# A change to a kernel

A Trainium2 kernel in raw Bass. Each change is traced through the code before it is run; then its result is given, and at the end why.

## The inputs

From the reference program:

~~~python
D_MODEL = 2048
BATCH = 1
SEQ = 128
DEPTH = 2
DEC_BATCH = 1
DEC_SEQ = 128
PAST_LEN = 128
GRID_W = 64
HEAD_DIM = 64
BLK = 128
A_HEADS = 8
A_KV_HEADS = 2
A_GROUP = A_HEADS // A_KV_HEADS
WIN = 128
DIFF_HEADS = 4
DIFF_V_DIM = 2 * HEAD_DIM
NA_HEADS = 8
NA_ROWS = 8
NA_COLS = 16
F_GROUPS = 4
F_GROUP_W = 128
N_BRANCH = 4
BR_W = A_HEADS * HEAD_DIM
IN_W = A_HEADS * HEAD_DIM + 2 * A_KV_HEADS * HEAD_DIM + 2 * DIFF_HEADS * 2 * HEAD_DIM + DIFF_HEADS * DIFF_V_DIM + 3 * NA_HEADS * HEAD_DIM + F_GROUPS * F_GROUP_W
N_GROUPS = 4
EXP_PER_GROUP = 4
N_EXPERTS = N_GROUPS * EXP_PER_GROUP
TOP_K = 2
D_EXPERT = 256
ROPE_BASE = 10000.0
EPS = 1e-6
NEG = -1e30
kernel_name = 'hybrid_diffusion_prefix_trunk_step'
F32 = jnp.float32
_drawn_inputs = setup_inputs
def setup_inputs(seed: int = 0) -> dict:
    key = jax.random.key(seed)
    ks = iter(jax.random.split(key, 40))
    def nrm(shape, scale=1.0):
        return jax.random.normal(next(ks), shape, F32) * scale
    D = D_MODEL
    return {
        'x_prompt': nrm((BATCH, SEQ, D)),
        'x_sample': nrm((DEC_BATCH, DEC_SEQ, D)),
        'cache_attn_k': nrm((DEC_BATCH, DEPTH, PAST_LEN, A_KV_HEADS, HEAD_DIM)),
        'cache_attn_v': nrm((DEC_BATCH, DEPTH, PAST_LEN, A_KV_HEADS, HEAD_DIM)),
        'cache_diff_k': nrm((DEC_BATCH, DEPTH, PAST_LEN, DIFF_HEADS, 2, HEAD_DIM)),
        'cache_diff_v': nrm((DEC_BATCH, DEPTH, PAST_LEN, DIFF_HEADS, DIFF_V_DIM)),
        'cache_na_k': nrm((DEC_BATCH, DEPTH, PAST_LEN, NA_HEADS, HEAD_DIM)),
        'cache_na_v': nrm((DEC_BATCH, DEPTH, PAST_LEN, NA_HEADS, HEAD_DIM)),
        'c': nrm((DEC_BATCH, D)),
        'c_ctx': nrm((D,)),
        'w_mod': nrm((DEPTH, D, 6 * D), D ** -0.5),
        'b_mod': nrm((DEPTH, 6 * D), 0.01),
        'norm1_g': 1.0 + nrm((DEPTH, D), 0.05),
        'w_in': nrm((DEPTH, D, IN_W), D ** -0.5),
        'attn_sink': nrm((DEPTH, A_HEADS)),
        'diff_lambda': nrm((DEPTH, 4, HEAD_DIM), 0.1),
        'diff_sub_g': 1.0 + nrm((DEPTH, DIFF_V_DIM), 0.05),
        'na_rpb': nrm((DEPTH, NA_HEADS, 2 * NA_ROWS - 1, 2 * NA_COLS - 1), 0.1),
        'w_branch': nrm((DEPTH, N_BRANCH, BR_W, D), BR_W ** -0.5),
        'w_gate': nrm((DEPTH, D, N_BRANCH * D), D ** -0.5),
        'b_gate': nrm((DEPTH, N_BRANCH * D), 0.01),
        'w_out': nrm((DEPTH, D, D), D ** -0.5),
        'norm2_g': 1.0 + nrm((DEPTH, D), 0.05),
        'w_router_group': nrm((DEPTH, D, N_GROUPS), D ** -0.5),
        'b_router_group': nrm((DEPTH, N_GROUPS), 0.01),
        'w_router_expert': nrm((DEPTH, D, N_EXPERTS), D ** -0.5),
        'b_router_expert': nrm((DEPTH, N_EXPERTS), 0.01),
        'w_exp_gate': nrm((DEPTH, N_EXPERTS, D, D_EXPERT), D ** -0.5),
        'w_exp_up': nrm((DEPTH, N_EXPERTS, D, D_EXPERT), D ** -0.5),
        'w_exp_down': nrm((DEPTH, N_EXPERTS, D_EXPERT, D), D_EXPERT ** -0.5),
        'final_g': 1.0 + nrm((D,), 0.05),
    }
def setup_inputs(seed=0):
    import zlib
    import numpy as np
    out = dict(_drawn_inputs(seed))
    spreads = {}
    factors = {'b_gate': 3.48,
     'b_router_group': 3.093,
     'attn_sink': 8.0,
     'na_rpb': 2.879,
     'b_router_expert': 3.01}
    for name, (base, spread) in spreads.items():
        noise = np.random.default_rng([zlib.crc32(name.encode()), seed]).standard_normal(out[name].shape)
        drawn = base * np.exp(spread * noise) if base else spread * noise
        out[name] = __import__('jax').numpy.asarray(drawn.astype(out[name].dtype))
    for name, factor in factors.items():
        out[name] = (out[name] * factor).astype(out[name].dtype)
    return out
~~~

## The kernel

This version passes the check below. Parts that the changes do not touch are left out, as marked.

~~~python
import math
from contextlib import ExitStack
import numpy as np
import concourse.bass as bass
from concourse import mybir
F32 = mybir.dt.float32
F32R = mybir.dt.float32r
U32 = mybir.dt.uint32
I32 = mybir.dt.int32
ALU = mybir.AluOpType
ACT = mybir.ActivationFunctionType
AX = mybir.AxisListType
P = 128
TILES = 2
PROMPT, SAMPLE = 0, 1
COLS = 512
KB = 4
# ... lines 18 to 20 left out
HALF = 2
HALVES = KB // HALF
HD = 64
EPS = 1e-6
GRID_W = 64
NA_ROWS, NA_COLS = 8, 16
PAD_W = 128
def need(engine, semaphore, count):
    if not (isinstance(count, int) and count <= 0):
        engine.wait_ge(semaphore, count)
class Cursor:
    def __init__(self):
        self.at = {}
        self.loop = None
        self.first = False
    def next(self, name):
        k = self.at.get(name, 0)
        self.at[name] = k + 1
        if self.loop is None:
            return k
        register, first, start, rates = self.loop
        return (register - first) * rates.get(name, 0) + k
    def done(self, name):
        k = self.next(name)
        self.at[name] -= 1
        return k
# ... lines 47 to 68 left out
def shape_constants():
# ... lines 70 to 77 left out
    ident = np.eye(P, dtype=np.float32)
    back = t // GRID_W * GRID_W + GRID_W - 1 - t % GRID_W
# ... lines 80 to 97 left out
    places, at = {}, 0
# ... lines 99 to 102 left out
def trunk(nc, io, places, sizes):
    D = io["x_prompt"].shape[2]
    DEPTH = io["attn_sink"].shape[0]
    NK = D // P
    NE, DE, IN_W = sizes
    NCH = D // COLS
    MODS = 6 * D // COLS
    UPC = NK // KB
    FIRST = 2 * D // COLS
    def mod_stage(l, stage):
        spans = {"fourier": [(l, MODS - 4, MODS - 3)], "attention": [(l, MODS - 3, MODS)]}
        if l + 1 < DEPTH:
            spans = {"fourier": [(l, MODS - 4, MODS - 2)], "attention": [(l, MODS - 2, MODS), (l + 1, 0, 4)],
                     "norm": [(l + 1, 4, FIRST)]}
        return [(m, c) for m, a, b in spans.get(stage, []) for c in range(a, b)]
# ... lines 118 to 120 left out
    STORES = 1 + 2 * NCH
    STAGES = ("fourier", "attention", "norm", "turn back")
    MOD_ORDER = [(0, c) for c in range(FIRST)] + [m for l in range(DEPTH) for s in STAGES for m in mod_stage(l, s)]
    A_H, B_H, C_H = 8, 4, 8
    AQ, AK, AV, BQ, BK, BV, CQ, CK, CV, FF = 0, 512, 640, 768, 1280, 1792, 2304, 2816, 3328, 3840
    IN_CHUNKS = IN_W // COLS
    IN_REST = IN_W - IN_CHUNKS * COLS
    GROUP_N = 4
# ... lines 129 to 134 stand in the diff
    with ExitStack() as ctx:
        spot = [(nc.sbuf_base + 31) // 32 * 32]
        def place(name, shape, dtype=F32, at=None):
            size = 4 * int(np.prod(shape[1:]))
            where = spot[0] if at is None else at
            t = nc.alloc_sbuf_tensor_at(name, shape, dtype, offset=where)
            if at is None:
                spot[0] += (size + 31) // 32 * 32
            return t
# ... lines 144 to 148 left out
        in_high = place("in_high", [P, NK, TILES, P], F32R)
        in_low = place("in_low", [P, NK, TILES, P], F32R)
        by_slot = place("by_slot", [P, NK, 2 * P], at=spot[0] - 32768)
        by_token_t = place("by_token_t", [P, NK, TILES, P], at=spot[0] - 16384)
        win_high = place("win_high", [P, NK, P], F32R, at=spot[0] - 16384)
        win_low = place("win_low", [P, NK, P], F32R, at=spot[0] - 8192)
        region = spot[0]
# ... lines 156 to 163 left out
        gate_mod_w = [place(f"gate_mod_w{i}", [P, KB, COLS], at=a) for i, a in enumerate((region + 32768, mix + 8192))]
        gate_mod_acc = place("gate_mod_acc", [P, 2, 2, COLS], at=mix)
        spot[0] += 4 * TILES * D
        hid_high = place("hid_high", [P, NE * 2, TILES, P], F32R, at=region)
        hid_low = place("hid_low", [P, NE * 2, TILES, P], F32R, at=region + 4 * NE * 2 * TILES * P)
        gate_row = place("gate_row", [P, TILES, D], at=mix)
        mixer_row = place("mixer_row", [P, TILES, D], at=region + 40960)
        merged_t_high = place("merged_t_high", [P, KB, TILES, P], F32R, at=region + 57344)
# ... lines 172 to 178 stand in the diff
        ones_at = spot[0] - 8192
        sig = place("sig", [P, TILES, COLS], at=spot[0] - 8192)
# ... lines 181 to 194 left out
        mod = place("mod", [P, 2, MODS * 4, 2])
        gains = place("gains", [P, 2 * DEPTH, NK])
        scale_t = place("scale_t", [P, NK, TILES])
# ... lines 198 to 219 left out
        sum_sq, rstd = small[:, 0:2], small[:, 2:4]
# ... lines 221 to 233 left out
        ident, mirror, mask = constant("ident"), constant("mirror"), constant("mask")
        fourier = constant("fourier")
        one = constant("which")[:, 1:2]
# ... lines 237 to 242 stand in the diff
        raw_in = [sem(f"raw_in{i}") for i in range(RAW_SLOTS)]
        high_ready, unit_used = sem("high_ready"), sem("unit_used")
        low_ready = [sem(f"low_ready{i}") for i in range(RAW_SLOTS)]
        chunk_read, gate_ready = sem("chunk_read"), sem("gate_ready")
        mod_in = [sem(f"mod_in{i}") for i in range(MOD_SLOTS)]
        dense_in = [sem(f"dense_in{i}") for i in range(2)]
        dense_used, dense_summed, dense_stored = sem("dense_used"), sem("dense_summed"), sem("dense_stored")
        mod_used, mod_copied, mod_turned, mod_stored = sem("mod_used"), sem("mod_copied"), sem("mod_turned"), sem("mod_stored")
        hid_turned, hid_high_ready, hid_stored = sem("hid_turned"), sem("hid_high_ready"), sem("hid_stored")
        start_in, start_turned, cond_sig, cond_ready = sem("start_in"), sem("start_turned"), sem("cond_sig"), sem("cond_ready")
# ... lines 253 to 258 stand in the diff
        cache_a_in, cache_bc_in, hankel_in, lam_in_s, router_in = sem("cache_a_in"), sem("cache_bc_in"), sem("hankel_in"), sem("lam_in_s"), sem("router_in")
        lam_sum_ready, lam_exp_ready = sem("lam_sum_ready"), sem("lam_exp_ready")
        hankel_ready = sem("hankel_ready")
        f_first, f_copied, f_second = sem("f_first"), sem("f_copied"), sem("f_second")
        qk_turned, qk_ready = sem("qk_turned"), sem("qk_ready")
        scored, top_ready, exp_ready, weights_ready = sem("scored"), sem("top_ready"), sem("exp_ready"), sem("weights_ready")
        p_turned, p_ready, pv_done, out_high, out_low = sem("p_turned"), sem("p_ready"), sem("pv_done"), sem("out_high"), sem("out_low")
        sub_squares, sub_mean, sub_root, sub_ready, sub_turned = sem("sub_squares"), sem("sub_mean"), sem("sub_root"), sem("sub_ready"), sem("sub_turned")
        row_cols_ready, rows_turned, rows_copied, rows_out, rows_in = sem("row_cols_ready"), sem("rows_turned"), sem("rows_copied"), sem("rows_out"), sem("rows_in")
        merged_turned, merged_high, merged_low = sem("merged_turned"), sem("merged_high"), sem("merged_low")
        routed, route_top, route_exp, comb_ready = sem("routed"), sem("route_top"), sem("route_exp"), sem("comb_ready")
        ones_ready = sem("ones_ready")
        final_in, gain_applied, prompt_scaled, sample_scaled = sem("final_in"), sem("gain_applied"), sem("prompt_scaled"), sem("sample_scaled")
        out_stored, cache_stored = sem("out_stored"), sem("cache_stored")
        x_ready = sem("x_ready")
        numbers_in, keys_ready, keys_spread, sort_ready = sem("numbers_in"), sem("keys_ready"), sem("keys_spread"), sem("sort_ready")
        unsort_turned, unsort_ready, comb_sorted = sem("unsort_turned"), sem("unsort_ready"), sem("comb_sorted")
        back_turned, back_copied = sem("back_turned"), sem("back_copied")
        sort_summed, slots_high, slots_low = sem("sort_summed"), sem("slots_high"), sem("slots_low")
        slots_kept = sem("slots_kept")
        windows_ready, window_high, window_low = sem("windows_ready"), sem("window_high"), sem("window_low")
        out_sorted_high, out_back, added = sem("out_sorted_high"), sem("out_back"), sem("added")
# ... lines 281 to 310 left out
        def _(sp):
# ... lines 312 to 459 left out
            for h in range(2):
                cols = slice(h * D // 2, (h + 1) * D // 2)
# ... lines 462 to 467 left out
        def _(act):
# ... lines 469 to 489 left out
            def split_early(half):
                if half == 0:
                    act.wait_ge(raw_in[at.parity("unit", RAW_SLOTS)], at.done(f"in{at.parity('unit', RAW_SLOTS)}") * 16 + 16)
                slot, part, u = at.parity("unit", RAW_SLOTS), at.parity("unit", SPLIT_SLOTS), at.done("unit")
                act.wait_ge(unit_used, (u - SPLIT_SLOTS) * HALVES + half + 1)
                ks = slice(half * HALF, (half + 1) * HALF)
                act.activation(high_w[:, part, ks, :], raw_w[:, slot, ks, :], ACT.Copy).then_inc(high_ready, 1)
                if half == HALVES - 1:
                    at.next("unit")
                    at.next(f"in{slot}")
            def mods_done():
                act.wait_ge(mod_used, mods_done.units)
            mods_done.units = UPC * FIRST
            def sum_squares(part):
                cols = slice((part + 1) * COLS if part else 0, (part + 2) * COLS)
                for t in range(TILES):
                    act.activation(square[:, t, cols], x[:, t, cols], ACT.Square, accum_out=parts_sq[:, t, part:part + 1]).then_inc(squares, 1)
            def modulate_quarter(l, g):
                act.wait_ge(scales_ready, KB * l + g + 1)
                for t in range(TILES):
# ... lines 510 to 512 left out
                    for k in range(KB):
                        kk = g * KB + k
                        done = act.activation(full[:, t, k * P:(k + 1) * P], turn_banks[t][:, k * P:(k + 1) * P], ACT.Identity,
                                              bias=mod[:, l, kk, t:t + 1], scale=scale_t[:, kk, t:t + 1])
# ... lines 517 to 525 left out
            for l in range(DEPTH):
# ... lines 527 to 588 left out
                def copy_qk(j):
# ... lines 590 to 592 left out
                    for i in range(TURNS[j]):
                        n = min(4, n_blocks(b, t) - 4 * i)
                        act.wait_ge(qk_turned, at.next("qk") + 1)
                        act.activation(qk_t[:, j % 2, 4 * i:4 * i + n, :],
                                       turn_banks[i % 2][:, 0:n * P].rearrange("p (k n) -> p k n", n=P), ACT.Copy,
                                       scale=HD ** -0.5 if i == 0 else 1.0).then_inc(qk_ready, 1)
                def exps(G):
# ... lines 600 to 606 left out
                    for r in range(4):
                        bank, c = score_row(G, r, t)
                        k = 4 * (G % 2) + r
                        done = act.activation(e_buf[:, G % 2, r * w:(r + 1) * w], bank[:, c:c + w], ACT.Exp,
                                              bias=neg_top[:, k:k + 1], accum_out=esum[:, k:k + 1])
# ... lines 612 to 667 left out
                def gates(n):
                    for b in range(4):
                        for j in range(UPC):
                            if b == 0 and j == 2:
# ... lines 672 to 674 left out
                                act.activation(bg_split[:, :], bg_raw[:, :], ACT.Copy).then_inc(bg_high, 1)
# ... lines 676 to 689 left out
                def merged_copies():
                    for t in range(TILES):
                        act.wait_ge(merged_turned, at.next("merged") + 1)
                        act.activation(merged_t_high[:, :, t, :], turn_banks[t][:, :].rearrange("p (k n) -> p k n", n=P), ACT.Copy).then_inc(merged_high, 1)
# ... lines 694 to 697 left out
                at.rounds(act, NCH, gates, W_OUT_SLOTS | {"chunk": NCH, "merged": TILES})
# ... lines 699 to 702 left out
                split_high()
                at.at["chunk"] += NCH
# ... lines 705 to 733 stand in the diff
                    for h in range(2):
                        act.activation(unsort[:, 2 * h:2 * h + 2, :, :].rearrange("p g t n -> p (g t n)"), turn_banks[h][:, :], ACT.Copy).then_inc(unsort_ready, 1)
                    act.activation(unsort_rest[:, :, :].rearrange("p t n -> p (t n)"), mod_bank[:, 0:TILES * P], ACT.Copy).then_inc(unsort_ready, 1)
                def gate_values(pair, after):
                    act.wait_ge(unit_used, (at.done("unit") - after) * HALVES)
                    need(act, chunk_read, at.done("chunk") - 1)
# ... lines 740 to 742 left out
                def hid_copy(e):
                    act.wait_ge(hid_turned, at.next("hid") + 1)
                    act.activation(hid_high[:, :, :, :].rearrange("p k t n -> p (k t n)")[:, bass.ds(e * 512, 512)],
                                   turn_banks[hid_copy.bank][:, :], ACT.Copy).then_inc(hid_high_ready, 1)
                def window_piece(j, first):
                    at.next("window")
                    if first is not None:
                        act.wait_ge(unit_used, (at.done("unit") - UPC + 1) * HALVES)
                        ks = slice(j * KB, (j + 1) * KB)
                        act.activation(win_high[:, ks, :], by_slot[:, ks, bass.ds(first, P)], ACT.Copy).then_inc(window_high, 1)
# ... lines 753 to 809 left out
            for h in range(2):
                cols = slice(h * D // 2, (h + 1) * D // 2)
                act.wait_ge(gain_applied, 1)
                act.activation(gained[:, SAMPLE, cols], gained[:, SAMPLE, cols], ACT.Copy,
                               scale=rstd[:, SAMPLE:SAMPLE + 1]).then_inc(sample_scaled, 1)
        @block.vector
        def _(dve):
# ... lines 817 to 850 left out
            def split_early(half):
                slot, part, u = at.parity("unit", RAW_SLOTS), at.parity("unit", SPLIT_SLOTS), at.done("unit")
                dve.wait_ge(high_ready, u * HALVES + half + 1)
                ks = slice(half * HALF, (half + 1) * HALF)
                dve.tensor_tensor(low_w[:, part, ks, :], raw_w[:, slot, ks, :], high_w[:, part, ks, :].bitcast(F32),
                                  ALU.subtract).then_inc(low_ready[slot], 1)
                if half == HALVES - 1:
                    at.next("unit")
# ... lines 859 to 863 left out
            def mod_store(layer, c):
# ... lines 865 to 867 left out
                dve.tensor_tensor(own, own, mod_bank[:, 0:8].rearrange("p (k w) -> p k w", w=2), ALU.add).then_inc(mod_stored, 1)
            def mod_step(units):
                for unit in range(max(units, 1)):
                    if at.done("mod_store") < at.done("mod_copy"):
                        mod_store(*MOD_ORDER[at.done("mod_store")])
                    if units:
                        at.at["mod_unit"] = at.done("mod_unit") + 1
                    if at.done("mod_unit") // UPC > at.done("mod_copy"):
                        mod_copy()
            def root_mean_square():
# ... lines 878 to 881 left out
                dve.tensor_scalar(sum_sq, sum_sq, 1.0 / D, EPS, ALU.mult, ALU.add).then_inc(mean_ready, 1)
                dve.wait_ge(root_ready, n + 1)
# ... lines 884 to 887 left out
            def scaled_quarters():
                for g in range(KB):
                    for t in range(TILES):
                        cols = slice(g * COLS, (g + 1) * COLS)
                        dve.tensor_scalar(normed[:, t, cols], x[:, t, cols], rstd[:, t:t + 1], None, ALU.mult).then_inc(quarter_scaled, 1)
            def low_quarter(l, g):
                for t in range(TILES):
                    dve.wait_ge(norm_high, 2 * KB * l + TILES * g + t + 1)
# ... lines 896 to 923 stand in the diff
            dve.tensor_copy(mod[:, :, :, :].rearrange("p l k w -> p (l k) w"),
                            mod_bank[:, 32:32 + DEPTH * MODS * 4].unsqueeze(2).broadcast_to([P, DEPTH * MODS * 4, 2]))
            dve.tensor_copy(gains[:, :, :].rearrange("p l k -> p (l k)"), mod_bank[:, 224:224 + 4 * NK])
            dve.tensor_tensor(cond[:, :, 0:2].rearrange("p k w -> p w k"),
                              mod_bank[:, 0:2 * NK].rearrange("p (w k) -> p w k", w=2),
                              sig[:, 0, 0:2 * NK].rearrange("p (w k) -> p w k", w=2), ALU.mult).then_inc(cond_ready, 1)
# ... lines 930 to 942 left out
            for l in range(DEPTH):
# ... lines 944 to 948 left out
                def w_in_pair(i):
                    unit_rows(i)
                    for d in range(DENSE):
                        slot = at.parity("dense", 2)
                        def products(k):
# ... lines 954 to 1017 left out
                def tops(G):
# ... lines 1019 to 1021 left out
                    for h in range(2):
                        bank, _ = score_row(G, h, t)
# ... lines 1024 to 1084 left out
                def merge(pair, b, n, after):
# ... lines 1086 to 1091 left out
                    cols = bass.ds(n * COLS, COLS)
# ... lines 1093 to 1102 left out
                def add_to_x(m, after):
# ... lines 1104 to 1107 left out
                    cols = slice(m * COLS, (m + 1) * COLS)
# ... lines 1109 to 1117 left out
                def unit_products(e, u):
                    c, j = e // UPC, e % UPC
                    slot = e % 2
                    def products(h):
# ... lines 1122 to 1175 left out
                gate_mod_store(1, NCH - 1)
# ... lines 1177 to 1179 left out
                add_to_x(1, 2)
                add_to_x(2, 1)
# ... lines 1182 to 1190 stand in the diff
                dve.drain()
                def best(cols):
                    for t in range(TILES):
                        dve.max(picked[:, t, :], route[:, t, cols])
                    dve.drain()
                    for t in range(TILES):
                        dve.max_index(picked_at[:, t, :], picked[:, t, :], route[:, t, cols])
# ... lines 1198 to 1200 left out
                dve.tensor_scalar(route[:, :, 41:42], picked[:, :, 0:1], -1.0, None, ALU.mult).then_inc(route_top, 1)
# ... lines 1202 to 1257 left out
                for t in range(TILES):
                    dve.tensor_scalar(comb[:, t, :], constant("which"), route[:, t, 44:45], route[:, t, 46:47], ALU.is_equal, ALU.mult)
                    dve.tensor_scalar(route[:, t, 48:64], constant("which"), route[:, t, 45:46], route[:, t, 47:48], ALU.is_equal, ALU.mult)
                dve.drain()
                dve.tensor_tensor(comb[:, :, :], comb[:, :, :], route[:, :, 48:64], ALU.add).then_inc(comb_ready, 1)
                for t in range(TILES):
# ... lines 1264 to 1277 stand in the diff
                    dve.tensor_copy(comb[:, :, :].rearrange("p t e -> p (t e)"), banks[4][:, 0:TILES * NE])
                    dve.drain()
                def hidden(pair, e):
                    n = at.next("hidden")
                    dve.wait_ge(gate_ready, n + 1)
                    need(dve, hid_turned, n)
# ... lines 1284 to 1287 left out
                def hid_rest(e, bank):
                    dve.wait_ge(hid_high_ready, at.next("hid") + 1)
                    cols = bass.ds(e * 512, 512)
# ... lines 1291 to 1341 left out
                def add_back(n, out):
                    dve.drain()
                    dve.wait_ge(out_back, at.next("add_back") * GROUP_N + GROUP_N)
                    cols = bass.ds(n * COLS, COLS)
# ... lines 1346 to 1376 left out
            for h in range(2):
                cols = slice(h * D // 2, (h + 1) * D // 2)
                dve.tensor_scalar(gained[:, PROMPT, cols], gained[:, PROMPT, cols], rstd[:, PROMPT:PROMPT + 1], None, ALU.mult).then_inc(prompt_scaled, 1)
        @block.tensor
        def _(pe):
            at = Cursor()
            def chunk(highs, lows, first_block, blocks, width=COLS, bias=None, before=None):
                pair = at.parity("chunk", 2)
                need(pe, chunk_read, at.next("chunk") - 1)
                for j in range(blocks // KB):
# ... lines 1387 to 1391 left out
                    for k in range(KB):
                        if k % HALF == 0:
                            pe.wait_ge(low_ready[slot], u * HALVES + k // HALF + 1)
                        kk = first_block + j * KB + k
# ... lines 1396 to 1406 left out
            def mod_units(units):
# ... lines 1408 to 1422 left out
            def mod_step(units):
                for unit in range(max(units, 1)):
                    if at.done("mod_unit") // UPC > at.done("mod_turn"):
                        mod_turn()
                    if units:
                        mod_units(1)
            def dense_sums(out, acc, chunks, count):
                need(pe, dense_stored, at.next("dense_sum") - 1)
# ... lines 1431 to 1434 left out
                            i = (d * 4 + k) * 2 + w
                            done = pe.matmul(out[:, i:i + 1], acc[:, d, w, k * P:(k + 1) * P], one, start=True, stop=True)
# ... lines 1437 to 1446 stand in the diff
                    i = 2 * KB * l + TILES * g + t
                    pe.wait_ge(quarter_scaled, i + 1)
                    need(pe, quarter_full, i - 1)
# ... lines 1450 to 1472 stand in the diff
                turn(mod_bank, 32 + l * MODS * 4, normed[0:MODS * 4, 0, (1 + l) * P:(2 + l) * P], MODS * 4)
            turn(mod_bank, 224, normed[0:4 * NK, 0, 3 * P:4 * P], 4 * NK).then_inc(start_turned, 1)
            pe.wait_ge(cond_ready, 1)
            turn_quarter(0, 0)
            for g in range(KB):
                mod_units(UPC)
# ... lines 1479 to 1481 left out
                mod_units(UPC)
                mod_turn()
# ... lines 1484 to 1489 stand in the diff
                        turn_quarter(l, j + 1)
                    pe.wait_ge(norm_low, 2 * KB * l + TILES * (j + 1))
                def w_in_pair(i):
                    for h in range(2):
                        chunk(in_high, in_low, 0, NK, before=before_unit if at.first and h == 0 else None)
                at.rounds(pe, IN_CHUNKS // 2, w_in_pair)
                chunk(in_high, in_low, 0, NK, IN_REST)
# ... lines 1497 to 1538 left out
                def scores(G):
# ... lines 1540 to 1543 left out
                    for r, (q, k, half, head) in enumerate(heads(b, g)):
                        rows = slice(half * HD, (half + 1) * HD)
                        bank, c = score_row(G, r, t)
# ... lines 1547 to 1592 left out
                def turn_normed():
                    pe.wait_ge(sub_ready, at.next("sub") + 1)
                    for h in range(B_H):
                        done = turn(banks[4], h * P, p_t[:, h, :])
                    done.then_inc(sub_turned, 1)
# ... lines 1598 to 1636 left out
                def gates(n):
                    for b in range(4):
                        chunk(in_high, in_low, 0, NK, bias=lambda pair: gate_bias(pair, b))
                        if b == 0 and not at.first:
                            pe.wait_ge(chunk_read, at.done("chunk") - 1)
# ... lines 1642 to 1647 left out
                        chunk(br_high, br_low, 4 * b, KB)
                        if b == 1 and not at.first:
                            w_out()
                        if b % 2:
                            for _ in range(UPC):
                                used = at.next("dense_done") + 1
# ... lines 1654 to 1666 stand in the diff
                    for k in range(KB):
                        done = turn(banks[i % 2], k * P, by_token_t[:, g * KB + k, t, :])
# ... lines 1669 to 1674 stand in the diff
                groups_of = ranks[:, 0:18].rearrange("p (t n) -> p t n", t=2)
                earlier = numbers[:, 2 * P:3 * P]
                pe.matmul(banks[4][:, 64:73], earlier, groups_of[:, 0, :], start=True, stop=True)
                pe.matmul(banks[4][:, 73:82], earlier, groups_of[:, 1, :], start=True, stop=False)
                pe.matmul(banks[4][:, 73:82], ones[:, :], groups_of[:, 0, :], start=False, stop=True)
# ... lines 1680 to 1692 stand in the diff
                    need(pe, slots_low, NK // 2 * l + q - 1)
                    for k in range(2):
                        for t in range(TILES):
                            kk = 2 * q + k
# ... lines 1697 to 1702 stand in the diff
                    pe.wait_ge(comb_ready, l + 1)
                    pe.wait_ge(windows_ready, l + 1)
# ... lines 1705 to 1725 left out
                def hid_turn(bank, half):
                    n = at.next("hid")
                    pe.wait_ge(chunk_read, at.done("chunk") - half)
# ... lines 1729 to 1733 left out
                def expert_chunk(turned_bank, piece, windows):
                    pair = at.parity("chunk", 2)
                    need(pe, chunk_read, at.next("chunk") - 1)
                    for j in range(UPC):
# ... lines 1738 to 1746 left out
                        for k in range(KB):
                            if k % HALF == 0:
                                pe.wait_ge(low_ready[slot], u * HALVES + k // HALF + 1)
                            kk = j * KB + k
# ... lines 1751 to 1778 left out
                def down_units(pair, g, windows):
                    for unit in (2 * g, 2 * g + 1):
# ... lines 1781 to 1783 left out
                        for k in range(KB):
                            if k % HALF == 0:
                                pe.wait_ge(low_ready[slot], u * HALVES + k // HALF + 1)
                            kk = unit * KB + k
# ... lines 1788 to 1804 left out
                def back(out, g, sorted_chunks):
# ... lines 1806 to 1809 left out
                def down_pair(i):
                    for h in range(2):
                        for g in range(GROUP_N):
                            pair = at.parity("chunk", 2)
                            need(pe, chunk_read, at.next("chunk") - 1)
                            of_windows(counts[g], lambda windows: down_units(pair, g, windows))
# ... lines 1816 to 1821 stand in the diff
            def norm_root(n):
                pool.wait_ge(mean_ready, n + 1)
                pool.tensor_tensor(rstd, sum_sq, minus_half[:, 0:TILES], ALU.pow).then_inc(root_ready, 1)
# ... lines 1825 to 1836 left out
def kernel(**inputs):
# ... lines 1838 to 1846 left out
    def units(name, w):
        k, n = w.shape[-2:]
        cols = min(COLS, n)
# ... lines 1850 to 1875 left out
~~~

## The check

Each version is built for the chip and then run in the instruction-level simulator with its race detector on. The run must end, and the outputs must be finite and agree with the reference within bounds. A version can fail by a data race, a semaphore race, a deadlock, NaN or inf, wrong values, a read of memory that it has not written, or a refusal by the build. The simulator fills memory that was never written with NaN and refuses most reads of bytes that still belong to an earlier tile.

## Change 1, to the kernel above

~~~diff
--- before.py
+++ after.py
@@ -129,6 +129,7 @@
     PER = NE // GROUP_N
     DOWN = GROUP_N * NCH
     LAYER_CHUNKS = IN_CHUNKS + 1 + (2 * 4 + NCH) * NCH + NE + DOWN
+    SORT_UNITS = (0, 0, 1, 1, 1, 1, 1, 3)
     EARLY = range(3, 3 + SPLIT_SLOTS * HALVES)
     W_OUT_SLOTS = {"unit": NCH} | {f"{n}{i}": NCH // RAW_SLOTS for n in ("in", "split") for i in range(RAW_SLOTS)}
     LAM = [0.8 - 0.6 * math.exp(-0.3 * l) for l in range(DEPTH)]
@@ -172,7 +173,10 @@
         merged_t_low = place("merged_t_low", [P, KB, TILES, P], F32R, at=region + 61440)
         normed = place("normed", [P, TILES, D], at=region + 4 * NE * 4 * TILES * P - 16384)
         square = place("square", [P, TILES, D], at=region + 16384)
-        router_raw = place("router_raw", [P, NK, 20], at=region + 32768)
+        router_flat = place("router_flat", [P, 20 * NK + 12], at=region + 32768)
+        router_raw = router_flat[:, 0:20 * NK].rearrange("p (k n) -> p k n", n=20)
+        router_parts = place("router_parts", [P, TILES, P], at=region + 34304)
+        router_fold = place("router_fold", [P, 20], at=region + 35328)
         qk_t = place("qk_t", [P, 2, 12, P], at=mix)
         hankel = place("hankel", [P, C_H, P], at=mix + 8 * 12 * P)
         e_buf = place("e_buf", [P, 2, 1024])
@@ -237,6 +241,7 @@
         fold = const[:, places["fold"][0]:places["fold"][0] + 2]
         banks = [ctx.enter_context(nc.psum_tensor(f"bank{i}", [P, 512], F32)) for i in range(8)]
         turn_banks, mod_bank = banks[5:7], banks[7]
+        norm_banks = (banks[5], banks[6], banks[2], banks[3])
         back_banks = (turn_banks, (banks[4], mod_bank))
         def sem(name):
             return ctx.enter_context(nc.semaphore(name))
@@ -253,6 +258,7 @@
         pick_in, pick_ready, vectors_in = sem("pick_in"), sem("pick_ready"), sem("vectors_in")
         bg_in, bg_clear, bg_high, bg_ready = sem("bg_in"), sem("bg_clear"), sem("bg_high"), sem("bg_ready")
         squares, mean_ready, root_ready, normed_ready = sem("squares"), sem("mean_ready"), sem("root_ready"), sem("normed_ready")
+        act_normed, act_full, parts_summed, parts_ready = sem("act_normed"), sem("act_full"), sem("parts_summed"), sem("parts_ready")
         norm_turned, norm_full, norm_high, norm_low = sem("norm_turned"), sem("norm_full"), sem("norm_high"), sem("norm_low")
         quarter_scaled, quarter_turned, quarter_full, scales_ready = sem("quarter_scaled"), sem("quarter_turned"), sem("quarter_full"), sem("scales_ready")
         roped = sem("roped")
@@ -705,29 +711,46 @@
                 for part in range(3):
                     act.wait_ge(chunk_read, at.done("chunk") - 2 + part)
                     sum_squares(part)
+                act.wait_ge(root_ready, 2 * l + 2)
+                for g in (2, 3):
+                    cols = slice(g * COLS, (g + 1) * COLS)
+                    act.activation(normed[:, SAMPLE, cols], x[:, SAMPLE, cols], ACT.Copy, scale=rstd[:, SAMPLE:SAMPLE + 1]).then_inc(act_normed, 1)
+                for g in range(KB):
+                    act.wait_ge(norm_turned, 2 * KB * l + 2 * g + 2)
+                    for k in range(KB):
+                        kk = g * KB + k
+                        done = act.activation(by_token_t[:, kk, SAMPLE, :], norm_banks[(2 * g + 1) % 4][:, k * P:(k + 1) * P], ACT.Identity,
+                                              bias=mod[:, l, 48 + kk, SAMPLE:SAMPLE + 1], scale=scale_t[:, kk, SAMPLE:SAMPLE + 1])
+                    done.then_inc(act_full, 1)
                 def copy_back(i):
                     act.wait_ge(back_turned, at.next("back_turned") + 1)
                     act.activation(by_token[:, i % 2, i // 2 * COLS:(i // 2 + 1) * COLS], banks[i % 2][:, :], ACT.Copy).then_inc(back_copied, 1)
-                for i in range(2):
+                for i in range(KB):
                     copy_back(i)
                 act.wait_ge(route_top, 2 * l + 1)
                 for t in range(TILES):
                     done = act.activation(route[:, t, 64:68], route[:, t, 0:4], ACT.Exp, bias=route[:, t, 41:42],
                                           accum_out=route[:, t, 42:43])
                 done.then_inc(route_exp, 1)
+                for i in range(KB, 2 * KB):
+                    copy_back(i)
                 act.wait_ge(route_top, 2 * l + 2)
                 act.activation(route[:, :, 43:44], route[:, :, 43:44], ACT.Exp).then_inc(route_exp, 1)
-                for i in range(2, 2 * KB):
-                    copy_back(i)
                 mods_done.units += UPC * len(mod_stage(l, "norm") + mod_stage(l, "turn back"))
                 for q in range(NK // 2):
                     act.wait_ge(sort_summed, NK // 2 * l + q + 1)
                     src = banks[2 + q % 2][:, :].rearrange("p (k n) -> p k n", k=2)
                     act.activation(win_high[:, 2 * q:2 * q + 2, :], src[:, :, 0:P], ACT.Copy).then_inc(slots_high, 1)
                     act.activation(by_slot[:, 2 * q:2 * q + 2, :], src, ACT.Copy).then_inc(slots_kept, 1)
+                    if mod_stage(l, "norm"):
+                        continue
                     if q == EARLY[0]:
                         mods_done()
                     if q in EARLY:
+                        split_early((q - EARLY[0]) % HALVES)
+                if mod_stage(l, "norm"):
+                    mods_done()
+                    for q in EARLY:
                         split_early((q - EARLY[0]) % HALVES)
                 def unsort_copies():
                     act.wait_ge(unsort_turned, l + 1)
@@ -896,28 +919,29 @@
                     dst = slice(g * KB, (g + 1) * KB)
                     dve.tensor_tensor(in_low[:, dst, t, :], full[:, t, :].rearrange("p (k n) -> p k n", n=P),
                                       in_high[:, dst, t, :].bitcast(F32), ALU.subtract).then_inc(norm_low, 1)
-            def norm2(l, mod_units=0):
-                shift, scale, gain = 48, 64, 2 * l + 1
+            def norm2(l):
+                dve.tensor_tensor(router_fold[:, :], ident[:, 0:20], ident[:, 32:52], ALU.add)
+                dve.memset(router_flat[:, 20 * NK:20 * NK + 12], 0.0)
+                dve.scalar_tensor_tensor(scale_t[:, :, :], mod[:, l, 64:64 + NK, :], 1.0,
+                                         gains[:, 2 * l + 1, :].unsqueeze(2).broadcast_to([P, NK, 2]), ALU.add, ALU.mult)
+                for c in (64, 96):
+                    dve.drain()
+                    dve.tensor_tensor(router_fold[:, :], router_fold[:, :], ident[:, c:c + 20], ALU.add)
                 root_mean_square()
-                dve.drain()
-                dve.scalar_tensor_tensor(scale_t[:, :, :], mod[:, l, scale:scale + NK, :], 1.0,
-                                         gains[:, gain, :].unsqueeze(2).broadcast_to([P, NK, 2]), ALU.add, ALU.mult)
-                def scaled(t):
-                    dve.tensor_scalar(normed[:, t, :], x[:, t, :], rstd[:, t:t + 1], None, ALU.mult).then_inc(normed_ready, 1)
-                scaled(0)
-                for i in range(2 * KB):
-                    t, g = i // KB, i % KB
-                    n = at.next("norm_group")
-                    dve.wait_ge(norm_turned, n + 1)
-                    dve.drain()
+                for g, t in ((0, 0), (0, 1), (1, 0), (1, 1), (2, 0), (3, 0)):
+                    cols = slice(g * COLS, (g + 1) * COLS)
+                    dve.tensor_scalar(normed[:, t, cols], x[:, t, cols], rstd[:, t:t + 1], None, ALU.mult).then_inc(normed_ready, 1)
+                for g in range(KB):
+                    dve.wait_ge(norm_turned, 2 * KB * l + 2 * g + 1)
                     for k in range(KB):
                         kk = g * KB + k
-                        done = dve.tensor_scalar(by_token_t[:, kk, t, :], turn_banks[i % 2][:, k * P:(k + 1) * P],
-                                                 scale_t[:, kk, t:t + 1], mod[:, l, shift + kk, t:t + 1], ALU.mult, ALU.add)
+                        done = dve.tensor_scalar(by_token_t[:, kk, PROMPT, :], norm_banks[2 * g % 4][:, k * P:(k + 1) * P],
+                                                 scale_t[:, kk, 0:1], mod[:, l, 48 + kk, 0:1], ALU.mult, ALU.add)
                     done.then_inc(norm_full, 1)
-                    if i == 0:
-                        scaled(1)
-                    mod_step(mod_units)
+                dve.wait_ge(parts_summed, l + 1)
+                for t in range(TILES):
+                    dve.tensor_copy(router_parts[:, t, :], banks[4 - 3 * t][:, 0:P]).then_inc(parts_ready, 1)
+                mod_step(len(mod_stage(l, "norm")) * UPC // 4)
             dve.wait_ge(cond_sig, 1)
             dve.memset(cond[:, :, :], 0.0)
             dve.drain()
@@ -1182,9 +1206,9 @@
                 add_to_x(3, 0)
                 dve.wait_ge(router_in, 32 * (l + 1))
                 dve.memset(route[:, :, 0:8], -3e38)
-                norm2(l, len(mod_stage(l, "norm")) * UPC // (2 * KB))
+                norm2(l)
                 dve.wait_ge(routed, l + 1)
-                logits = banks[4][:, 0:64].rearrange("p (t n) -> p t n", t=2)
+                logits = banks[4][:, 2 * P:2 * P + 64].rearrange("p (t n) -> p t n", t=2)
                 for a, n, c in ((0, 4, 0), (8, 16, 4)):
                     dve.tensor_tensor(route[:, :, a:a + n], logits[:, :, c:c + n],
                                       router_b[:, l, c:c + n].unsqueeze(1).broadcast_to([P, 2, n]), ALU.add)
@@ -1264,14 +1288,19 @@
                     for g in range(GROUP_N):
                         done = dve.tensor_scalar(sort_windows[:, t, g, :], numbers[:, 0:P], in_window[:, t, g:g + 1], None, ALU.is_equal)
                 done.then_inc(windows_ready, 1)
-                for _ in range(2 * KB):
-                    mod_step(len(mod_stage(l, "turn back")) * UPC // (2 * KB))
-                mod_step(0)
+                mod_step(len(mod_stage(l, "norm")) * UPC // 4)
                 for q in range(NK // 2):
                     dve.wait_ge(slots_kept, NK // 2 * l + q + 1)
                     src = banks[2 + q % 2][:, :].rearrange("p (k n) -> p k n", k=2)[:, :, 0:P]
                     dve.tensor_tensor(win_low[:, 2 * q:2 * q + 2, :], src, win_high[:, 2 * q:2 * q + 2, :].bitcast(F32), ALU.subtract).then_inc(slots_low, 1)
-                    if q in EARLY:
+                    if not mod_stage(l, "norm"):
+                        if q in EARLY:
+                            split_early((q - EARLY[0]) % HALVES)
+                    elif q:
+                        mod_step(SORT_UNITS[q])
+                if mod_stage(l, "norm"):
+                    mod_step(0)
+                    for q in EARLY:
                         split_early((q - EARLY[0]) % HALVES)
                 def comb_copy():
                     dve.wait_ge(comb_sorted, l + 1)
@@ -1437,10 +1466,15 @@
                 done.then_inc(dense_summed, 1)
             def turn(bank, col, src, width=P):
                 return pe.transpose(bank[:, col:col + width], src, ident[0:src.shape[0], 0:src.shape[0]])
-            def route_logits(i):
-                t, g = i // KB, i % KB
-                for k in range(g * KB, (g + 1) * KB):
-                    done = pe.matmul(banks[4][:, t * 32:t * 32 + 20], by_token_t[:, k, t, :], router_raw[:, k, :], start=k == 0, stop=k == NK - 1)
+            def keep_clock(bank, operand, products):
+                for _ in range(products):
+                    pe.matmul(bank[:, :], operand[:, 0:P], operand, start=True, stop=True)
+            def route_parts(i):
+                t, g = i % 2, i // 2
+                for k in range(KB):
+                    kk = g * KB + k
+                    done = pe.matmul(banks[4 - 3 * t][32 * k:32 * k + 32, 0:P], router_flat[:, 20 * kk:20 * kk + 32],
+                                     by_token_t[:, kk, t, :], start=g == 0, stop=g == KB - 1)
                 return done
             def turn_quarter(l, g):
                 for t in range(TILES):
@@ -1450,23 +1484,31 @@
                     for k in range(KB):
                         done = turn(turn_banks[t], k * P, normed[:, t, (g * KB + k) * P:(g * KB + k + 1) * P])
                     done.then_inc(quarter_turned, 1)
-            def norm2(mods=0):
+            def norm2(l, mods):
+                def turn_normed(i):
+                    t, g = i % 2, i // 2
+                    if t and g >= 2:
+                        pe.wait_ge(act_normed, 2 * l + g - 1)
+                    else:
+                        pe.wait_ge(normed_ready, 6 * l + min(i + 1, 4) + (g - 1 if g >= 2 else 0))
+                    for k in range(KB):
+                        done = turn(norm_banks[i % 4], k * P, normed[:, t, (g * KB + k) * P:(g * KB + k + 1) * P])
+                    done.then_inc(norm_turned, 1)
+                for i in range(4):
+                    turn_normed(i)
                 for i in range(2 * KB):
-                    t, g = i // KB, i % KB
-                    n = at.next("norm_group")
-                    if g == 0:
-                        pe.wait_ge(normed_ready, at.next("norm") + 1)
-                    need(pe, norm_full, n - 1)
-                    for k in range(KB):
-                        done = turn(turn_banks[i % 2], k * P, normed[:, t, (g * KB + k) * P:(g * KB + k + 1) * P])
-                    done.then_inc(norm_turned, 1)
-                    mod_step(mods)
-                    if i >= 2:
-                        route_logits(i - 2)
-                pe.wait_ge(norm_full, at.done("norm_group") - 1)
-                route_logits(2 * KB - 2)
-                pe.wait_ge(norm_full, at.done("norm_group"))
-                route_logits(2 * KB - 1).then_inc(routed, 1)
+                    pe.wait_ge(act_full if i % 2 else norm_full, KB * l + i // 2 + 1)
+                    done = route_parts(i)
+                    if i + 4 < 2 * KB:
+                        turn_normed(i + 4)
+                    elif i == 2 * KB - 1:
+                        done.then_inc(parts_summed, 1)
+                    if i % 2:
+                        mod_step(mods)
+                pe.wait_ge(parts_ready, TILES * (l + 1))
+                for t in range(TILES):
+                    done = pe.matmul(banks[4][:, 2 * P + t * 32:2 * P + t * 32 + 20], router_parts[:, t, :], router_fold[:, :], start=True, stop=True)
+                done.then_inc(routed, 1)
             pe.wait_ge(start_in, 16 * (3 + DEPTH + 2 * DEPTH))
             turn(mod_bank, 0, normed[0:2 * NK, 0, 0:P], 2 * NK)
             for l in range(DEPTH):
@@ -1484,6 +1526,8 @@
             pe.wait_ge(pick_ready, 1)
             for l in range(DEPTH):
                 if l:
+                    pe.wait_ge(added, NCH * l - 1)
+                    keep_clock(turn_banks[0], hid_low[:, 0:2, :, :].rearrange("p k t n -> p (k t n)"), 20)
                     turn_quarter(l, 0)
                 def before_unit(j):
                     if l and j + 1 < KB:
@@ -1654,13 +1698,15 @@
                         if b == 3:
                             dense_sums(mod_bank, gate_mod_acc, (1,), used)
                 at.rounds(pe, NCH, gates, {n: k for n, k in W_OUT_SLOTS.items() if n[:2] != "in"} | {"chunk": NCH, "merged": TILES})
+                keep_clock(turn_banks[0], in_high[:, 0:2, :, :].rearrange("p k t n -> p (k t n)"), 12)
                 pe.wait_ge(chunk_read, at.done("chunk"))
                 turn_merged()
                 w_out()
                 pe.wait_ge(dense_stored, STORES * (l + 1))
                 pe.wait_ge(router_in, 32 * (l + 1))
-                norm2(len(mod_stage(l, "norm")) * UPC // (2 * KB))
-                mod_step(0)
+                keep_clock(turn_banks[0], in_high[:, 0:2, :, :].rearrange("p k t n -> p (k t n)"), 24)
+                mods = len(mod_stage(l, "norm")) * UPC // 16
+                norm2(l, mods)
                 def turn_back(i):
                     t, g = i % 2, i // 2
                     need(pe, back_copied, 2 * KB * l + i - 1)
@@ -1669,6 +1715,7 @@
                     done.then_inc(back_turned, 1)
                 for i in range(2):
                     turn_back(i)
+                mod_step(0)
                 pe.wait_ge(keys_ready, l + 1)
                 pe.wait_ge(numbers_in, 16 * (l + 1))
                 pe.wait_ge(ones_ready, l + 1)
@@ -1680,13 +1727,10 @@
                 for t in range(TILES):
                     done = pe.matmul(banks[4][:, 82:91], ones[:, :], groups_of[:, t, :], start=t == 0, stop=t == 1)
                 done.then_inc(keys_spread, 1)
-                mods = len(mod_stage(l, "turn back")) * UPC // (2 * KB)
-                mod_step(mods)
-                mod_step(mods)
                 for i in range(2, 2 * KB):
                     turn_back(i)
-                    mod_step(mods)
-                mod_step(0)
+                    if i in (2, 3, 5, 7):
+                        mod_step(mods)
                 pe.wait_ge(sort_ready, l + 1)
                 pe.wait_ge(back_copied, 2 * KB * (l + 1))
                 for q in range(NK // 2):
@@ -1697,6 +1741,9 @@
                             done = pe.matmul(banks[2 + q % 2][:, k * 2 * P:(k + 1) * 2 * P], by_token[:, t, kk * P:(kk + 1) * P], sort[:, t, :],
                                              start=t == 0, stop=t == 1)
                     done.then_inc(sort_summed, 1)
+                    if q:
+                        mod_step(mods * SORT_UNITS[q])
+                mod_step(0)
                 counts = [pe.value_load(spans[0:1, 1, g * PER:g * PER + 1], min_val=0, max_val=2 * P) for g in range(GROUP_N)]
                 pe.wait_ge(slots_low, NK // 2 * (l + 1))
                 def sort_outputs():
@@ -1816,6 +1863,7 @@
                             if g or h or not at.first:
                                 back(back_banks[h if g else (h + 1) % 2], (g - 1) % GROUP_N, at.done("chunk") - 1)
                 at.rounds(pe, NCH // 2, down_pair)
+                keep_clock(banks[2 * (at.done("chunk") % 2)], hid_high[:, 0:2, :, :].rearrange("p k t n -> p (k t n)"), 9)
                 back(back_banks[1], GROUP_N - 1, at.done("chunk"))
         @block.gpsimd
         def _(pool):
~~~

### Trace

1. Hunks in order.
- Constants: `SORT_UNITS`, eight entries summing to 8.
- Placement: `router_flat` (332 floats, region+32768), `router_parts` (1024 B at +34304), `router_fold` (80 B at +35328).
- `norm_banks` = banks 5, 6, 2, 3. New semaphores `act_normed`, `act_full`, `parts_summed`, `parts_ready`.
- Scalar queue: scales half of the columns of the sample rows, modulates the SAMPLE tile, and does four `copy_back` before the first exponential and four more before the second. Early splits move after the sort in layer 0.
- Vector queue: `norm2` rewritten, logits moved to columns 256:320 of bank 4, `mod_step` calls regrouped.
- Tensor queue: `keep_clock`, `route_parts`, new `norm2`, and `mod_step` calls placed in the turn back and the sort.

2. Placement. `router_flat` ends at 32768+1328 = 34096, below 34304; parts end at 35328, where fold begins, ending at 35408. `normed` starts at region+49152 and `square` ends at region+32768. `hid_low` covers these bytes, but the vector queue waits `routed` before `hid_rest`, and `routed` follows the last PE reads of flat, parts and fold. Closed.

3. Router arithmetic. Block kk=15 reads columns 300:332; 320:332 come from `dve.memset(router_flat[:, 20 * NK:20 * NK + 12], 0.0)`. Outputs at partitions 32k, k=0..3, are legal column tiles per the Trainium skill's TensorE page (0/32/64/96). `start=g == 0` clears one quadrant of the bank, so the four k groups do not clear each other. `router_fold` holds 1 where p%32 == n for n<20, so rows 20..31 of each quadrant are dropped. The memset precedes two `dve.drain()` and then `norm_full`, on which PE waits. Closed.

4. Counts in `norm2`, layer 0. Vector increments `normed_ready` six times. PE waits: i=0 →1, i=3 →4, i=4 →5, i=6 →6. Sample quarters 2 and 3 wait `act_normed` 1 and 2. `norm_turned` for i is i+1; vector waits 2g+1 and scalar 2g+2, with matching banks 2g%4 and (2g+1)%4. Turn i+4 follows the wait on the reader of i, so no bank is overwritten early. Layer 1 adds 6, 2, 8 and 4 respectively. `root_ready` 2l+2 is the second root of the layer. Closed.

5. Banks and aliases. Sample columns 1024: of `normed` land on `merged_t_low`; the scalar write follows `root_ready`, which follows `add_to_x(3, 0)` and so the last `w_out`. Part sums use bank 4 and bank 1; `turn_back(1)` writes bank 1 after `parts_ready` was waited. The layer-0 `keep_clock` calls before `norm2` write bank 5 and read `in_high`; bank 5's merged readers come before `w_out`, whose waits are left out. For layer 1, `added` >= 3 covers the chunk that used `back_banks[0]`, if `added` counts one per chunk (that line is left out). No fault shown.

6. Modulation units, layer 0. `mod_stage(0, "norm")` is chunks 4..7 of layer 1: 4 chunks, 16 units, `mods` = 1. PE: four in `norm2`, four in the turn back (i = 2, 3, 5, 7), eight in the sort. Vector: 4 + 4 + 8. Totals agree, so no unit is missing. The order between queues remains.

7. First chunk A. PE issues u1..u4 in `norm2`. Vector's `mod_step` at the end of `norm2` reaches `mod_copy` on its fourth trip. PE's `mod_step(0)` after `turn_back(1)` runs `mod_turn`, which leaves A's columns where `mod_store` reads them: `mod_bank[:, 0:8]`. The next vector call able to run `mod_store` among the printed lines is `mod_step(len(mod_stage(l, "norm")) * UPC // 4)` after `done.then_inc(windows_ready, 1)`. Question: can PE start u5 before that store, and does the store depend on PE?

8. PE side. After `keys_spread` the loop is `turn_back(2)`, then `mod_step(mods)` with one unit: u5, the first of chunk B. The body of `mod_units` is left out. The printed lines give the modulation path only `mod_bank`, and 512 fp32 columns fill a bank, so an accumulator there overlaps columns 0:8. Restarting before A is stored would overwrite it or collide in the bank, which the Trainium skill's PSUM page calls an error. So u5 must wait for `mod_stored` of A, if the accumulator is in that bank. The sort part fits this: `SORT_UNITS[1]` is 0, giving a turn and a store before u9.

9. Vector side. Before `windows_ready` stands the `comb` computation, incrementing `comb_ready`. It reads `route[:, t, 46:47]` and `47:48`, weights built from the exponentials signalled by `route_exp`. The waits are in left-out lines, but those weights cannot be formed before the exponentials.

10. Scalar side. It now runs `for i in range(KB): copy_back(i)` before waiting `route_top` for the first exponential, then copies 4..7 before the second. `copy_back(3)` waits for the fourth `back_turned` increment.

11. Closing the chain. `turn_back(3)` is behind u5 on the PE queue. u5 waits for the store of A; the store is behind `comb`; `comb` needs the first `route_exp`; that is behind `copy_back(3)`, which needs `turn_back(3)`. This is a cycle. The old order escaped it: scalar did only copies 0 and 1 before the exponentials, and all 16 norm units ran inside `norm2`, where each vector `mod_step` could store.

12. A second dependence: PE waits `keys_ready` before `turn_back(2)`. If that needed `route_exp`, the new four-copy order would stall even earlier; its producer is left out, so this stays open. Group keys may need only the argmax.

13. Could a left-out vector line store A earlier? A `mod_step` between lines 1202 and 1257 would break the cycle, but the printed regrouping shows none. Layer 1 has no norm units, so only layer 0 is exposed.

14. Remaining sort steps: vector q=1 `mod_step(0)` stores B after PE's q=1 turn, and q=2 onward proceeds alike. The three units at q=7 finish D, and both sides flush with `mod_step(0)` before the early splits. No further fault.

15. Weighing. The arithmetic and the norm counts close. The exposed place is u5 between `turn_back(2)` and `turn_back(3)`, combined with four copies ahead of the exponential. It rests on `mod_units` guarding the single modulation bank by `mod_stored`; without that guard the result would be a PSUM race instead. The forecast is a deadlock in layer 0, with real doubt because the unit's own wait is not printed.

Verdict before the run: it deadlocks (chance of passing: 40 in 100).

### Result

The version passed the check.

## Why change 1 passed

A near version read memory that it had not written, or went out of bounds:

~~~text
RuntimeError: Attempt to read data for sbuf tensor router_flat_79 (id: 36) accessed memory that's potentially conflicting with
  - router_raw_78 (line 141, 
~~~

From that version to this one:

~~~diff
--- before.py
+++ after.py
@@ -174,6 +174,6 @@
         normed = place("normed", [P, TILES, D], at=region + 4 * NE * 4 * TILES * P - 16384)
         square = place("square", [P, TILES, D], at=region + 16384)
-        router_raw = place("router_raw", [P, NK, 20], at=region + 32768)
         router_flat = place("router_flat", [P, 20 * NK + 12], at=region + 32768)
+        router_raw = router_flat[:, 0:20 * NK].rearrange("p (k n) -> p k n", n=20)
         router_parts = place("router_parts", [P, TILES, P], at=region + 34304)
         router_fold = place("router_fold", [P, 20], at=region + 35328)
@@ -940,5 +940,6 @@
                     done.then_inc(norm_full, 1)
                 dve.wait_ge(parts_summed, l + 1)
-                dve.tensor_copy(router_parts[:, :, :].rearrange("p t n -> p (t n)"), banks[4][:, 0:TILES * P]).then_inc(parts_ready, 1)
+                for t in range(TILES):
+                    dve.tensor_copy(router_parts[:, t, :], banks[4 - 3 * t][:, 0:P]).then_inc(parts_ready, 1)
                 mod_step(len(mod_stage(l, "norm")) * UPC // 4)
             dve.wait_ge(cond_sig, 1)
@@ -1473,5 +1474,5 @@
                 for k in range(KB):
                     kk = g * KB + k
-                    done = pe.matmul(banks[4][32 * k:32 * k + 32, t * P:(t + 1) * P], router_flat[:, 20 * kk:20 * kk + 32],
+                    done = pe.matmul(banks[4 - 3 * t][32 * k:32 * k + 32, 0:P], router_flat[:, 20 * kk:20 * kk + 32],
                                      by_token_t[:, kk, t, :], start=g == 0, stop=g == KB - 1)
                 return done
@@ -1505,5 +1506,5 @@
                     if i % 2:
                         mod_step(mods)
-                pe.wait_ge(parts_ready, l + 1)
+                pe.wait_ge(parts_ready, TILES * (l + 1))
                 for t in range(TILES):
                     done = pe.matmul(banks[4][:, 2 * P + t * 32:2 * P + t * 32 + 20], router_parts[:, t, :], router_fold[:, :], start=True, stop=True)
~~~

The new `route_parts` reads the router weights 32 columns at a time as `router_flat[:, 20 * kk:20 * kk + 32]`, while the name `router_raw` remains for the weights themselves. The passing version makes that name a view: `router_raw = router_flat[:, 0:20 * NK].rearrange("p (k n) -> p k n", n=20)`. Bytes filled under `router_raw` then belong to `router_flat`, and the memset fills the last 12 columns, 320 to 332, under the same tensor.

The near version placed `router_raw` and `router_flat` as two separate tensors at `region + 32768`. Its message names both: a read of `router_flat_79` met bytes "potentially conflicting with" `router_raw_78`. The rule comes from the check, which refuses most reads of bytes still belonging to an earlier tile. Before the change only `router_raw` was read, so nothing conflicted.

A second place was also repaired. With both token tiles' sums in `banks[4]`, `start=g == 0` for t=1 would clear the bits of t=0 over the same bank and quadrants, and t=0 at g=1 would overwrite its first quarter. That rule is the Trainium skill's PSUM page; the failure was not run, since the near version stopped earlier. `banks[4 - 3 * t][32 * k:32 * k + 32, 0:P]` separates the two groups into banks 4 and 1.

On a chip. No chip run of this version is shown, and a pass in the simulator leaves that open.

The trace in hindsight. Step 11 went wrong at "This is a cycle". Step 8 had said only: "So u5 must wait for `mod_stored` of A, if the accumulator is in that bank". The condition became a fact in step 11, "u5 waits for the store of A", and the cycle hung on it. No printed line of `mod_units` shows that wait or its output bank. Step 13 then took the absence of a printed `mod_step` in the `comb` part as evidence of none. The run shows no cycle; which premise is false the printed lines do not settle. The printed lines supported only the conditional, too little for a deadlock forecast.

Step 2 added up bytes and lifetimes but never asked under which name the weights are written and read. The line `router_raw = router_flat[:, 0:20 * NK].rearrange(...)` answers it. Step 2 also wrote "Closed" without naming `gate_mod_w0`, whose 8192 bytes start at `region + 32768` too; `dve.wait_ge(router_in, 32 * (l + 1))` stands before the new writes, but what that load waits for is left out. Step 3 compared only the four k groups; step 5 noted "bank 4 and bank 1" without saying that this keeps the two t groups from clearing each other. The counts in steps 2, 4 and 6 hold.

To carry over. When a change reads existing bytes through a new, wider tensor, check that the old name is a view of it and not a second placement; when two accumulations interleave, check that their `start` matmuls do not share a bank and quadrant.
